# A change to a kernel

A Trainium2 kernel in Tile for eight cores. Each change is traced through the code before it is run; then its result is given, and at the end why.

## The inputs

From the reference program:

~~~python
D_MODEL = 1024
BATCH = 1
SEQ = 256
DEPTH = 1
RG_WIDTH = D_MODEL
RG_BLOCKS = 8
RG_CONV = 4
RG_C = 8.0
SG_WIDTH = D_MODEL
SG_GROUPS = 8
SG_CHUNK = 128
ATT_HEADS = 8
HEAD_DIM = D_MODEL // ATT_HEADS
ATT_WIDTH = ATT_HEADS * HEAD_DIM
MOBA_BLOCK = 256
MOBA_TOPK = 3
Q_CHUNK = 16
D_FF = 3 * D_MODEL
FFN_CONV = 3
LN_EPS = 1e-5
DEEPNORM_ALPHA = (2 * DEPTH) ** 0.25
DEEPNORM_BETA = (8 * DEPTH) ** -0.25
NEG = -1e30
IN_WIDTHS = (RG_WIDTH, RG_WIDTH, SG_WIDTH, SG_WIDTH, ATT_WIDTH, ATT_WIDTH, ATT_WIDTH,
             D_MODEL, D_MODEL, D_MODEL)
D_IN = sum(IN_WIDTHS)
IN_SPLITS = tuple(sum(IN_WIDTHS[:i]) for i in range(1, len(IN_WIDTHS)))
kernel_name = "hybrid_rglru_gmlp_moba_deepnorm"
_first_inputs = setup_float32
_narrow_inputs = setup_float32
~~~

The reference program's inputs, by name, type and shape, before any split over the cores:

~~~text
x: bfloat16 [1, 256, 1024]
w_in: bfloat16 [1, 1024, 10240]
conv_rg_w: bfloat16 [1, 4, 1024]
conv_rg_b: bfloat16 [1, 1024]
w_rgate: bfloat16 [1, 8, 128, 128]
b_rgate: bfloat16 [1, 1024]
w_igate: bfloat16 [1, 8, 128, 128]
b_igate: bfloat16 [1, 1024]
lru_lambda: bfloat16 [1, 1024]
sgu_ln_g: bfloat16 [1, 1024]
sgu_ln_b: bfloat16 [1, 1024]
w_spatial: bfloat16 [1, 8, 128, 128]
b_spatial: bfloat16 [1, 8, 128]
w_out: bfloat16 [1, 1024, 1024]
ln_mix_g: bfloat16 [1, 1024]
ln_mix_b: bfloat16 [1, 1024]
w_ffn_up: bfloat16 [1, 1024, 6144]
conv_ffn_w: bfloat16 [1, 3, 3072]
conv_ffn_b: bfloat16 [1, 3072]
w_ffn_down: bfloat16 [1, 3072, 1024]
ln_ffn_g: bfloat16 [1, 1024]
ln_ffn_b: bfloat16 [1, 1024]
~~~

## The kernel

This version passes the check below.

~~~python
from concourse import bass, mybir
F32 = mybir.dt.float32
F32R = mybir.dt.float32r
BF = mybir.dt.bfloat16
ACT = mybir.ActivationFunctionType
OP = mybir.AluOpType
GROUPS = [list(range(8))]
ALPHA = 2.0 ** 0.25
EPS = 1e-5
SCALE = 128.0 ** -0.5
NEG = -1e30
SV, Q, K, AX, V, SU, AG, GA, GS, GM = 3, 4, 5, 0, 6, 2, 1, 7, 8, 9
LOAD_ORDER = (SV, AX, Q, K, V, SU, AG, GA, GS, GM)
def input_shard_spec():
    ax = ("core_a", "core_b", "hbm")
    return {
        "w_rgate": (None, ax, None, None),
        "w_igate": (None, ax, None, None),
        "w_spatial": (None, ax, None, None),
        "b_spatial": (None, ax, None),
        "conv_rg_w": (None, None, ax),
        "conv_rg_b": (None, ax),
        "b_rgate": (None, ax),
        "b_igate": (None, ax),
        "lru_lambda": (None, ax),
        "sgu_ln_g": (None, ax),
        "sgu_ln_b": (None, ax),
        "w_out": (None, None, ax),
        "conv_ffn_w": (None, None, ax),
        "conv_ffn_b": (None, ax),
        "w_ffn_down": (None, ax, None),
    }
def kernel(tc, ins, outs):
    nc = tc.nc
    E = mybir.EngineType
    with (
        tc.sbuf_pool(name="sb", bufs=1) as sb,
        tc.psum_pool(name="pp", bufs=1) as pp,
    ):
        def P(n, shape=(128, 512), dt=F32):
            return pp.tile(list(shape), dt, name=f"P{n}", tag=f"P{n}")
        def S(name, shape, dt=BF):
            return sb.tile(list(shape), dt, name=name, tag=name)
        stat_all = S("stat_all", [128, 8, 12], F32)
        mer_all = [S(f"mer_all{i}", [128, 8, 128]) for i in range(2)]
        z_all = [S("z_all0", [128, 8, 130]), S("z_all1", [128, 8, 128])]
        zst_all = [S(f"zst_all{i}", [128, 9, 2], F32) for i in range(2)]
        zr_all = S("zr_all", [128, 2, 128])
        rc = [S(f"rc{j}", [128, n]) for j, n in enumerate((1028, 514, 516))]
        fin_all = [S(f"fin_all{i}", [64, 8, 256]) for i in range(2)]
        with tc.collective(
            replica_groups=GROUPS,
            shared_outs=[t[:] for t in (stat_all, *mer_all, zr_all, *rc, *fin_all)]
            + [t[:, 0:8] for t in zst_all]
            + [t[:, :, 0:128] for t in z_all],
            sems=17,
        ) as cc:
            with tc.manual_schedule(engines={E.PE, E.Activation, E.DVE, E.Pool, E.SP}):
                body(tc, nc, ins, outs, cc, cc.sems, P, S, stat_all, mer_all, z_all, zst_all, zr_all, rc, fin_all)
def body(tc, nc, ins, outs, cc, sem, P, S, stat_all, mer_all, z_all, zst_all, zr_all, rc, fin_all):
    ins = {k: v[:] for k, v in ins.items()}
    ve, sc, gp, pe, sy = nc.vector, nc.scalar, nc.gpsimd, nc.tensor, nc.sync
    AXX = mybir.AxisListType.X
    def bcast(dst, src, s, pat, kind="repeat", **kw):
        return cc.remote_dma_broadcast_einops(dst, src, remote_sem=s, **{kind: pat}, **kw)
    x_sb = S("x_sb", [128, 2, 1024])
    xin = ins["x"][0].rearrange("(i p) c -> p i c", p=128)
    sy.dma_start(out=x_sb[:, 0], in_=xin[:, 0])
    sc.dma_start(out=x_sb[:, 1], in_=xin[:, 1])
    pid_s = sy.partition_id()
    win = ins["w_in"][0].rearrange("(k p) (g c) -> p k g c", p=128, g=10)
    w = {g: S(f"w{g}", [128, 8, 128]) for g in LOAD_ORDER}
    def after(inst, *earlier):
        for e in earlier:
            tc.add_manual_dep(inst.ins, e.ins.name, mybir.DependencyInfo(
                mybir.DependencyClass.Sync, mybir.DependencyReason.DATA), reason="load order")
    def load_w(g, *earlier):
        if g in LOAD_ORDER[-2:]:
            for ks in (slice(0, 6), slice(6, 8)):
                sy.dma_start(out=w[g][:, ks], in_=win[:, ks, g, bass.ds(pid_s * 128, 128)])
            return
        after(sy.dma_start(out=w[g][:], in_=win[:, :, g, bass.ds(pid_s * 128, 128)]), *earlier)
    vecA = S("vecA", [5, 128])
    vecB = S("vecB", [3, 128])
    vec2 = S("vec2", [30, 128])
    wri = S("wri", [128, 2, 128])
    sc.dma_start(out=vecA[4:5], in_=ins["lru_lambda"])
    sc.dma_start(out=vecA[0:4], in_=ins["conv_rg_w"][0])
    for g in LOAD_ORDER[:3]:
        load_w(g)
    wsrc = S("wsrc", [128, 512])
    ve.memset(wsrc[:], 0.0)
    ident = S("ident", [128, 128])
    ve.memset(ident[:], 1.0)
    gp.affine_select(out=ident[:], in_=ident[:], pattern=[[-1, 128]], compare_op=OP.is_equal,
                     fill=0.0, base=0, channel_multiplier=1)
    gp.dma_start(out=vecB[0:1, :], in_=ins["conv_rg_b"])
    gp.dma_start(out=vecB[1:2, :], in_=ins["b_rgate"])
    gp.dma_start(out=vecB[2:3, :], in_=ins["b_igate"])
    gp.dma_start(out=wri[:, 0], in_=ins["w_rgate"][0, 0])
    gp.dma_start(out=wri[:, 1], in_=ins["w_igate"][0, 0])
    cmask = S("cmask", [128, 128])
    ve.memset(cmask[:], 0.0)
    gp.affine_select(out=cmask[:], in_=cmask[:], pattern=[[-1, 128]], compare_op=OP.is_ge,
                     fill=NEG, base=0, channel_multiplier=1)
    triu = S("triu", [128, 128])
    ve.memset(triu[:], 1.0)
    gp.affine_select(out=triu[:], in_=triu[:], pattern=[[1, 128]], compare_op=OP.is_ge,
                     fill=0.0, base=0, channel_multiplier=-1)
    wsp = S("wsp", [128, 128])
    gp.dma_start(out=wsp[:], in_=ins["w_spatial"][0, 0])
    bs_row = S("bs_row", [1, 128])
    gp.dma_start(out=bs_row[:], in_=ins["b_spatial"][0])
    gp.dma_start(out=vec2[28:29, :], in_=ins["sgu_ln_g"])
    gp.dma_start(out=vec2[29:30, :], in_=ins["sgu_ln_b"])
    gp.dma_start(out=vec2[0:9, :], in_=ins["conv_ffn_w"][0].rearrange("t (m c) -> (t m) c", c=128))
    gp.dma_start(out=vec2[9:12, :], in_=ins["conv_ffn_b"].rearrange("o (m c) -> (o m) c", c=128))
    gp.dma_start(out=vec2[12:20, :], in_=ins["ln_mix_g"].rearrange("o (m c) -> (o m) c", c=128))
    gp.dma_start(out=vec2[20:28, :], in_=ins["ln_mix_b"].rearrange("o (m c) -> (o m) c", c=128))
    scr = S("scr", [128, 1], F32)
    one = S("one", [128, 1], F32)
    ve.memset(one[:], 0.5)
    def table(f):
        sc.activation(scr[:], one[:], f)
    table(ACT.Softplus)
    def warm(n, bank=7):
        ps = P(bank)
        for _ in range(n):
            pe.matmul(ps[:], wsrc[:, 0:128], wsrc[:], start=True, stop=True)
    warm(6)
    ones_r = S("ones_r", [1, 128])
    ve.memset(ones_r[:], 1.0)
    ones_m = S("ones_m", [128, 128])
    ve.memset(ones_m[:], 1.0)
    mhalf = S("mhalf", [128, 1], F32)
    ve.memset(mhalf[:], -0.5)
    xpad = S("xpad", [128, 259])
    ve.memset(xpad[:, 0:3], 0.0)
    hpad = S("hpad", [128, 3, 258])
    ve.memset(hpad[:, :, 0:2], 0.0)
    sel = S("sel", [128, 4, 16, 4])
    ve.memset(sel[:], 0.0)
    inv = S("inv", [128, 1])
    ve.memset(inv[:], 1.0 / 1024)
    epsc = S("epsc", [128, 1], F32)
    ve.memset(epsc[:], EPS)
    for i in range(2):
        ve.memset(zst_all[i][:, 8, 0:1], 0.0)
        ve.memset(zst_all[i][:, 8, 1:2], EPS)
    sbc = S("sbc", [128, 3, 128])
    cm = [S(f"cm{i}", [128, 128]) for i in range(2)]
    for t in (sbc, *cm):
        gp.memset(t[:], 0.0)
    gbp = S("gbp", [128, 8, 128])
    gp.memset(gbp[:], 0.0)
    pid_v = ve.partition_id()
    identf = S("identf", [128, 128], F32)
    ve.tensor_copy(identf[:], ident[:])
    identr = S("identr", [128, 128], F32R)
    ve.tensor_copy(identr[:], ident[:])
    s16 = S("s16", [128, 16])
    with nc.allow_low_precision("exact 0/1 sums"):
        ve.tensor_reduce(s16[:], ident[:].rearrange("p (r t) -> p t r", t=16), AXX, OP.add)
    for q in range(4):
        ve.tensor_copy(sel[:, q, :, q], s16[:])
    b16 = S("b16", [128, 16], F32)
    ve.tensor_reduce(b16[:], ident[:].rearrange("p (h t q) -> p t h q", h=2, q=4), mybir.AxisListType.XY, OP.add)
    blk = S("blk", [128, 2, 16, 4])
    ve.tensor_scalar(blk[:].rearrange("p h t q -> p t h q"), b16[:].unsqueeze(2).unsqueeze(3).broadcast_to([128, 16, 2, 4]),
                     1.0 / 1024, None, OP.mult)
    selm = S("selm", [128, 2, 16, 4])
    ve.tensor_scalar(selm[:].rearrange("p h t q -> p t h q"), s16[:].unsqueeze(2).unsqueeze(3).broadcast_to([128, 16, 2, 4]),
                     -1.0 / 1024, None, OP.mult)
    selo = S("selo", [128, 8, 16], F32R)
    ve.tensor_copy(selo[:], identf[:, bass.ds(pid_v * 16, 16)].unsqueeze(1).broadcast_to([128, 8, 16]))
    selh = S("selh", [128, 2, 16, 4])
    for h in range(2):
        ve.tensor_copy(selh[:, h], ident[:].rearrange("p (q h t) -> p h t q", q=4, h=2)[:, h])
    oneh8 = S("oneh8", [8, 8, 16])
    ve.tensor_copy(oneh8[:], ident[0:8, 0:8].unsqueeze(2).broadcast_to([8, 8, 16]))
    oneh = S("oneh", [8, 2, 16, 4])
    ve.tensor_copy(oneh[:].rearrange("p h t q -> p h q t"),
                   ident[0:8, 0:8].rearrange("p (q h) -> p h q", h=2).unsqueeze(3).broadcast_to([8, 2, 4, 16]))
    xT = S("xT", [128, 8, 256])
    for i in range(2):
        tp = P(i, [128, 8, 128], BF)
        for k in range(8):
            pe.transpose(tp[:, k], x_sb[:, i, k * 128:(k + 1) * 128], ident[:])
        xt_done = ve.tensor_copy(xT[:, 0:4, i * 128:(i + 1) * 128], tp[:, 0:4])
        sc.copy(xT[:, 4:8, i * 128:(i + 1) * 128], tp[:, 4:8])
    load_w(LOAD_ORDER[3], xt_done)
    load_w(LOAD_ORDER[4])
    row8 = S("row8", [8, 4, 128])
    for n, nm in enumerate(("ln_mix_g", "ln_mix_b", "ln_ffn_g", "ln_ffn_b")):
        sy.dma_start(out=row8[:, n], in_=ins[nm].rearrange("o (r c) -> (o r) c", r=8))
    vA = P(2, [128, 6], BF)
    pe.transpose(vA[:, 0:5], vecA[:], ident[0:5, 0:5])
    vca = S("vca", [128, 5], F32)
    ve.tensor_copy(vca[:], vA[:, 0:5])
    sp = S("sp", [128, 1], F32)
    sc.activation(sp[:], vca[:, 4:5], ACT.Softplus, scale=-1.0)
    table(ACT.Gelu_apprx_tanh)
    sp4 = S("sp4", [128, 2], F32)
    ve.tensor_scalar(sp4[:, 0:1], sp[:], 4.0, None, OP.mult)
    ve.tensor_scalar(sp4[:, 1:2], sp[:], -4.0, None, OP.mult)
    dg = S("dg", [128, 4, 128])
    for k in range(4):
        ve.tensor_scalar(dg[:, k], ident[:], vca[:, k:k + 1], None, OP.mult)
    def proj(g, bank):
        ps = P(bank, [128, 256])
        for k in range(8):
            pe.matmul(ps[:], w[g][:, k], xT[:, k], start=(k == 0), stop=(k == 7))
        return ps
    def proj_tok(g, bank):
        ps = P(bank, [128, 2, 128])
        for i in range(2):
            for k in range(8):
                pe.matmul(ps[:, i], xT[:, k, i * 128:(i + 1) * 128], w[g][:, k], start=(k == 0), stop=(k == 7))
        return ps
    svps = proj_tok(SV, 6)
    sv = S("sv", [128, 2, 128], F32)
    sc.activation(sv[:], svps[:], ACT.Gelu_apprx_tanh)
    table(ACT.Exp)
    stat = S("stat", [128, 12], F32)
    for i in range(2):
        st_done = ve.bn_stats(stat[:, i * 6:(i + 1) * 6], sv[:, i])
    for g in LOAD_ORDER[5:]:
        load_w(g, *((st_done,) if g == LOAD_ORDER[5] else ()))
    inc = bcast(stat_all[:], stat[:], sem[0], "R p f -> S p R f")
    cc.wait_inc(sem[0], inc, acquire=[stat_all[:]])
    warm(2)
    ps = proj(AX, 4)
    ve.tensor_copy(xpad[:, 3:259], ps[:])
    vB = P(2, [128, 4], BF)
    pe.transpose(vB[:, 0:3], vecB[:], ident[0:3, 0:3])
    warm(1)
    cps = P(5, [128, 256])
    for k in range(4):
        pe.matmul(cps[:], dg[:, k], xpad[:, k:k + 256], start=(k == 0), stop=(k == 3))
    vcb = S("vcb", [128, 3], F32)
    ve.tensor_copy(vcb[:], vB[:, 0:3])
    xc = S("xc", [128, 256])
    ve.tensor_scalar(xc[:], cps[:], vcb[:, 0:1], None, OP.add)
    hb = S("hb", [128, 2], F32)
    ve.tensor_scalar(hb[:], vcb[:, 1:3], 0.5, None, OP.mult)
    ps = proj(Q, 0)
    qT = S("qT", [128, 256])
    sc.mul(qT[:], ps[:], SCALE)
    rg = P(6, [128, 2, 256])
    for j in range(2):
        pe.matmul(rg[:, j], wri[:, j], xc[:], start=True, stop=True)
    th = S("th", [128, 2, 256], F32)
    for j in range(2):
        sc.activation(th[:, j], rg[:, j], ACT.Tanh, bias=hb[:, j:j + 1], scale=0.5)
    a_t = S("a_t", [128, 256], F32)
    sc.activation(a_t[:], th[:, 0], ACT.Exp, bias=sp4[:, 1:2], scale=sp4[:, 1:2])
    tz = S("tz", [128, 256], F32)
    sc.activation(tz[:], th[:, 0], ACT.Tanh, bias=sp4[:, 0:1], scale=sp4[:, 0:1])
    wps = P(2, [128, 128], BF)
    pe.transpose(wps[:], wsp[:], ident[:])
    wT = S("wT", [128, 128])
    ve.tensor_mul(wT[:], wps[:], triu[:])
    ax_own = S("ax_own", [128, 256], F32)
    ve.tensor_scalar(ax_own[:].unsqueeze(1), xT[:, bass.ds(pid_v, 1), :], ALPHA, None, OP.mult)
    ps = proj(K, 1)
    kT = S("kT", [128, 256])
    ve.tensor_copy(kT[:], ps[:])
    ix = S("ix", [128, 256], F32)
    ve.scalar_tensor_tensor(ix[:], th[:, 1], 1.0, xc[:], OP.add, OP.mult)
    rps = P(3, [128, 2, 128])
    pe.matmul(rps[:, 0], ones_m[:], wT[:], start=True, stop=True)
    pe.matmul(rps[:, 1], ones_r[:], bs_row[:], start=True, stop=True)
    lgs = []
    for i in range(2):
        n = 128 * (i + 1)
        lg = P((2, 4)[i], [128, 256])
        pe.matmul(lg[:, n - 128:n], ident[:], cmask[:], start=True, stop=False, skip_group_check=True)
        lgs.append(lg)
    for i in range(2):
        n = 128 * (i + 1)
        if i:
            pe.matmul(lgs[i][:, 0:128], qT[:, 128:256], kT[:, 0:128], start=False, stop=False, skip_group_check=True)
        pe.matmul(lgs[i][:, n - 128:n], qT[:, i * 128:(i + 1) * 128], kT[:, n - 128:n], start=False, stop=True,
                  skip_group_check=True)
    nmax = S("nmax", [128, 2], F32)
    rsum = S("rsum", [128, 2], F32)
    rinv = S("rinv", [128, 2], F32)
    p = [S(f"p{i}", [128, 128 * (i + 1)]) for i in range(2)]
    pn = [S(f"pn{i}", [128, 128 * (i + 1)]) for i in range(2)]
    asq = S("asq", [128, 256], F32)
    om = S("om", [128, 256], F32)
    for i in range(2):
        n = 128 * (i + 1)
        ve.tensor_reduce(nmax[:, i:i + 1], lgs[i][:, 0:n], AXX, OP.max, negate=True)
        if i == 0:
            ve.tensor_mul(asq[:], a_t[:], a_t[:])
        else:
            ve.scalar_tensor_tensor(om[:], asq[:], 1.0, tz[:], OP.add, OP.mult)
        sc.activation(p[i][:], lgs[i][:, 0:n], ACT.Exp, bias=nmax[:, i:i + 1], accum_out=rsum[:, i:i + 1])
        if i == 0:
            bsb = S("bsb", [128, 128], F32)
            sc.copy(bsb[:], rps[:, 1])
    sq = S("sq", [128, 256], F32)
    table(ACT.Sqrt)
    sc.activation(sq[:], om[:], ACT.Sqrt)
    table(ACT.Gelu_apprx_tanh)
    mv = S("mv", [128, 2, 2], F32)
    sview = stat_all[:].rearrange("p r (i s) -> p i r s", i=2)
    for i in range(2):
        ve.bn_aggr(mv[:, i], sview[:, i])
    ve.tensor_scalar(mv[:, :, 1], mv[:, :, 1], EPS, None, OP.add)
    rs = S("rs", [128, 2], F32)
    gp.tensor_tensor(rs[:], mv[:, :, 1], mhalf[:].broadcast_to([128, 2]), OP.pow)
    for i in range(2):
        ve.reciprocal(rinv[:, i:i + 1], rsum[:, i:i + 1])
        ve.tensor_scalar(pn[i][:], p[i][:], rinv[:, i:i + 1], None, OP.mult)
    ps = proj_tok(V, 5)
    v_sb = S("v_sb", [128, 2, 128])
    ve.tensor_copy(v_sb[:], ps[:])
    supS = proj(SU, 0)
    su = S("su", [128, 256])
    sc.activation(su[:], supS[:], ACT.Gelu_apprx_tanh)
    tps = P(1, [128, 3, 128], BF)
    pT = S("pT", [128, 3, 128])
    for blkno, (i, j) in enumerate(((0, 0), (1, 0), (1, 1))):
        pe.transpose(tps[:, blkno], pn[i][:, j * 128:(j + 1) * 128], ident[:])
    ve.tensor_copy(pT[:], tps[:])
    vn = S("vn", [128, 2, 128])
    for i in range(2):
        ve.tensor_scalar(vn[:, i], sv[:, i], mv[:, i, 0:1], rs[:, i:i + 1], OP.subtract, OP.mult)
    u_t = S("u_t", [128, 256], F32)
    ve.tensor_mul(u_t[:], sq[:], ix[:])
    h_t = S("h_t", [128, 256], F32)
    ve.tensor_tensor_scan(h_t[:], a_t[:], u_t[:], 0.0, OP.mult, OP.add)
    vps2 = P(4, [128, 30], BF)
    pe.transpose(vps2[:], vec2[:], ident[0:30, 0:30])
    vc2 = S("vc2", [128, 30], F32)
    ve.tensor_copy(vc2[:], vps2[:])
    gp.tensor_copy(gbp[:, :, 0], vc2[:, 12:20])
    gp.tensor_copy(gbp[:, :, 1], vc2[:, 20:28])
    agps = proj(AG, 7)
    ga = S("ga", [128, 256])
    sc.activation(ga[:], agps[:], ACT.Gelu_apprx_tanh)
    rsb = S("rsb", [128, 128], F32)
    ve.scalar_tensor_tensor(rsb[:], rps[:, 0], vc2[:, 29:30], bsb[:], OP.mult, OP.add)
    yps = P(2, [128, 256])
    pe.matmul(yps[:, 0:128], v_sb[:, 0], pT[:, 0], start=True, stop=True)
    pe.matmul(yps[:, 128:256], v_sb[:, 0], pT[:, 1], start=True, stop=False)
    pe.matmul(yps[:, 128:256], v_sb[:, 1], pT[:, 2], start=False, stop=True)
    sps = P(6, [128, 256])
    for i in range(2):
        pe.matmul(sps[:, i * 128:(i + 1) * 128], vn[:, i], wT[:], start=True, stop=True)
    ym = S("ym", [128, 256])
    sc.copy(ym[:], yps[:])
    ya = S("ya", [128, 256])
    ve.scalar_tensor_tensor(ya[:], h_t[:], 0.5, ga[:], OP.mult, OP.mult)
    ys = S("ys", [128, 2, 128])
    for i in range(2):
        ve.scalar_tensor_tensor(ys[:, i], sps[:, i * 128:(i + 1) * 128], vc2[:, 28:29], rsb[:], OP.mult, OP.add)
    gaps = proj(GA, 1)
    tgA = S("tgA", [128, 256])
    sc.activation(tgA[:], gaps[:], ACT.Tanh, scale=0.5)
    mA = S("mA", [128, 256])
    ve.scalar_tensor_tensor(mA[:], tgA[:], 1.0, ya[:], OP.add, OP.mult)
    ys2 = S("ys2", [128, 256])
    ve.tensor_mul(ys2[:], ys[:].rearrange("p i c -> p (i c)"), su[:])
    may = S("may", [128, 256])
    ve.tensor_add(may[:], mA[:], ym[:])
    gsps = proj(GS, 4)
    tgS = S("tgS", [128, 256])
    sc.activation(tgS[:], gsps[:], ACT.Tanh, scale=0.5)
    mS = S("mS", [128, 256])
    m01 = S("m01", [128, 256])
    half = lambda t, i: t[:, i * 128:(i + 1) * 128]
    tgM = S("tgM", [128, 256])
    mM = S("mM", [128, 256])
    mer = S("mer", [128, 256])
    incs = []
    gmps = [P((0, 3)[i], [128, 128]) for i in range(2)]
    for i in range(2):
        for k in range(8):
            pe.matmul(gmps[i][:], w[GM][:, k], xT[:, k, i * 128:(i + 1) * 128], start=(k == 0), stop=(k == 7))
    for i in range(2):
        ve.scalar_tensor_tensor(half(mS, i), half(tgS, i), 1.0, half(ys2, i), OP.add, OP.mult)
        sc.activation(half(tgM, i), gmps[i][:], ACT.Tanh, scale=0.5)
        add = lambda: ve.tensor_add(half(m01, i), half(may, i), half(mS, i))
        if i == 0:
            add()
        ve.tensor_mul(half(mM, i), half(tgM, i), half(ym, i))
        if i == 1:
            add()
        mer_done = ve.tensor_add(half(mer, i), half(m01, i), half(mM, i))
        for o, t, s_ in (((mer_all[0][:, :, 0:64], mer[:, 0:64], sem[1]), (mer_all[0][:, :, 64:128], mer[:, 64:128], sem[15]))
                         if i == 0 else ((mer_all[1][:], half(mer, 1), sem[2]),)):
            incs.append((s_, bcast(o, t, s_, "R (a j) f -> S (R a) j f", sizes={"j": 8}), o))
    for s_, inc, o in incs:
        cc.wait_inc(s_, inc, acquire=[o])
    rows = {}
    rmix = P(5, [128, 2, 128])
    pe.matmul(rmix[:], oneh8[:].rearrange("p r t -> p (r t)"), row8[:, 0:2], start=True, stop=True)
    rffn = P(6, [128, 2, 128])
    pe.matmul(rffn[:], oneh[:].rearrange("p h t q -> p (h t q)"), row8[:, 2:4], start=True, stop=True)
    wo = S("wo", [128, 8, 128])
    sy.dma_start(out=wo[:], in_=ins["w_out"][0].rearrange("(p j) c -> p j c", j=8))
    wup = S("wup", [128, 2, 8, 384])
    wupd = ins["w_ffn_up"][0].rearrange("(k p) (g c) -> p g k c", p=128, g=2)
    def load_up(g, k0, k1, *earlier):
        after(sy.dma_start(out=wup[:, g, k0:k1], in_=wupd[:, g, k0:k1, bass.ds(pid_s * 384, 384)]), *earlier)
    for k in (0, 2, 4):
        load_up(0, k, k + 2)
    load_up(0, 6, 7)
    load_up(0, 7, 8, mer_done)
    for ps, n, nm, f in ((rmix, 0, "ln_mix_g", 1.0), (rmix, 1, "ln_mix_b", ALPHA),
                         (rffn, 0, "ln_ffn_g", 1.0), (rffn, 1, "ln_ffn_b", 1.0)):
        rows[nm] = S("row_" + nm, [128, 128], F32)
        sc.mul(rows[nm][:], ps[:, n], f)
    dgf = S("dgf", [128, 3, 128])
    for t in range(3):
        sc.activation(dgf[:, t], ident[:], ACT.Copy, scale=vc2[:, 3 * t + 2:3 * t + 3])
    ve.tensor_copy(z_all[0][:, :, 128], vc2[:, 12:20])
    ve.tensor_copy(z_all[0][:, :, 129], vc2[:, 20:28])
    rowps = P(5, [128, 384])
    def rows_g(ks):
        for k in ks:
            pe.matmul(rowps[:], gbp[:, k], wup[:, 0, k], start=(k == 0), stop=(k == 7))
    g_own = S("g_own", [128, 2], F32)
    ve.tensor_copy(g_own[:, 0:1], vc2[:, bass.ds(pid_v + 12, 1)])
    ve.tensor_scalar(g_own[:, 1:2], g_own[:, 0:1], 0.5, None, OP.mult)
    axg = S("axg", [128, 256], F32)
    ve.tensor_scalar(axg[:], ax_own[:], g_own[:, 0:1], None, OP.mult)
    warm(2)
    rows_g(range(0, 3))
    mps = [P(i, [128, 128]) for i in (0, 7, 1)]
    z = S("z", [128, 256])
    gz = S("gz", [128, 256])
    zsq = S("zsq", [128, 256])
    zst = S("zst", [128, 2, 2], F32)
    incs = [0, 0]
    parts = ((0, slice(0, 64), z_all[0][:, :, 0:64], sem[3]), (0, slice(64, 128), z_all[0][:, :, 64:128], sem[16]),
             (1, slice(128, 256), z_all[1][:], sem[4]))
    z_done = []
    def mix(n):
        i, c, o, s_ = parts[n]
        d = slice(c.start - 128 * i, c.stop - 128 * i)
        for k in range(8):
            pe.matmul(mps[n][:, 0:d.stop - d.start], wo[:, k], mer_all[i][:, k, d], start=(k == 0), stop=(k == 7))
    def share(n):
        i, c, o, s_ = parts[n]
        m = mps[n][:, 0:c.stop - c.start]
        z_done.append(ve.scalar_tensor_tensor(gz[:, c], m, g_own[:, 1:2], axg[:, c], OP.mult, OP.add))
        incz.append((s_, bcast(o, gz[:, c], s_, "R p f -> S p R f"), o))
        ve.scalar_tensor_tensor(z[:, c], m, 0.5, ax_own[:, c], OP.mult, OP.add)
    def moments_z(i):
        zps = P(2 + i, [128, 2])
        for j, t in enumerate((z, zsq)):
            pe.matmul(zps[:, j:j + 1], half(t, i), inv[:], start=True, stop=True)
        sc.copy(zst[:, i], zps[:])
        incs[i] = bcast(zst_all[i][:, 0:8], zst[:, i], sem[9 + i], "R p f -> S p R f")
    incz = []
    for n in range(2):
        mix(n)
        share(n)
    ve.tensor_mul(half(zsq, 0), half(z, 0), half(z, 0))
    rows_g((3, 4))
    mix(2)
    moments_z(0)
    share(2)
    zsq_done = ve.tensor_mul(half(zsq, 1), half(z, 1), half(z, 1))
    load_up(1, 0, 1, z_done[0])
    load_up(1, 1, 3, zsq_done)
    load_up(1, 3, 6)
    load_up(1, 6, 8)
    wd = S("wd", [128, 3, 1024])
    wdd = ins["w_ffn_down"][0].rearrange("(k p) c -> p k c", p=128)
    sy.dma_start(out=wd[:, 0], in_=wdd[:, 0])
    sy.dma_start(out=wd[:, 1:3], in_=wdd[:, 1:3])
    for s_, inc, o in incz:
        cc.wait_inc(s_, inc, acquire=[o])
    cols = (130, 128)
    G = [P(2 * i, [128, 3, 128]) for i in range(2)]
    U = [None] * 2
    fold = [S(f"fold{g}", [128, 3, 128]) for g in range(2)]
    def up_quarter(q, ks):
        c = slice(q * 64, q * 64 + 64)
        for k in ks:
            for mi in range(3):
                pe.matmul(G[0][:, mi, c], wup[:, 0, k, mi * 128:(mi + 1) * 128], z_all[0][:, k, c],
                          start=(q == 0 and k == 0 and mi == 0), stop=False, skip_group_check=True)
    def up(g, i, mis=range(3), ks=range(8)):
        if g and U[i] is None:
            U[i] = P(2 * i + 1, [128, 3, cols[i]])
        for mi in mis:
            for k in ks:
                pe.matmul((G, U)[g][i][:, mi], wup[:, g, k, mi * 128:(mi + 1) * 128], z_all[i][:, k, 0:(cols[i] if g else 128)],
                          start=(mi == 0 and k == 0), stop=False, skip_group_check=True)
    def rows_a():
        ve.tensor_copy(sbc[:, :, 0:2], U[0][:, :, 128:130])
    def rows_b():
        rp = P(7, [128, 3, 128], BF)
        for mi in range(3):
            pe.transpose(rp[:, mi], sbc[:, mi], ident[:])
        sc.copy(fold[1][:], rp[:])
    mr = S("mr", [128, 2, 128])
    rstd = S("rstd", [128, 2, 128], F32)
    def close(g, i):
        for mi in range(3):
            pe.matmul((G, U)[g][i][:, mi, 0:128], fold[g][:, mi], mr[:, i], start=False, stop=True,
                      skip_group_check=True)
    sm = S("sm", [128, 2, 2], F32)
    nr = S("nr", [128, 2, 2], F32)
    nrr = S("nrr", [128, 2, 2], F32R)
    var = S("var", [128, 2, 1], F32)
    cr = S("cr", [128, 2, 128], F32R)
    def stats_a(i):
        ve.tensor_reduce(sm[:, i], zst_all[i][:].rearrange("p r s -> p s r"), AXX, OP.add)
        ve.scalar_tensor_tensor(var[:, i], sm[:, i, 0:1], sm[:, i, 0:1], sm[:, i, 1:2], OP.mult, OP.subtract, reverse1=True)
        gp.tensor_tensor(nr[:, i, 1:2], var[:, i], mhalf[:], OP.pow)
        ve.tensor_scalar(nr[:, i, 0:1], sm[:, i, 0:1], -1.0, None, OP.mult)
        ve.tensor_copy(cm[i][:, 0:1], nr[:, i, 0:1])
    def stats_b(i):
        ve.tensor_copy(cr[:, i], nr[:, i, 1:2].broadcast_to([128, 128]))
        ve.tensor_mul(cm[i][:, 1:2], var[:, i], nr[:, i, 1:2])
    def stats_c(i):
        bp = P(7, [128, 128])
        pe.matmul(bp[:], cr[:, i], identr[:], start=True, stop=True)
        bm = P(4, [128, 128])
        pe.matmul(bm[:], cm[i][:], ident[:], start=True, stop=True)
        ve.tensor_copy(rstd[:, i], bp[:])
        sc.copy(mr[:, i], bm[:])
    yos = S("yo", [128, 2, 128])
    ysum = S("ysum", [128, 2])
    ost = S("ost", [128, 2, 2], F32)
    yt = S("yt", [128, 2, 128], F32)
    osp = [None]
    def own_p():
        osp[0] = P(6, [128, 2, 2])
        pe.matmul(osp[0][:], selo[:].rearrange("p r t -> p (r t)"), nrr[:], start=True, stop=True)
    def own_a():
        cc.wait_inc(sem[11], inczr, acquire=[zr_all[:]])
        ve.tensor_copy(ost[:], osp[0][:])
        ve.tensor_scalar(ost[:, :, 1], ost[:, :, 1], ALPHA, None, OP.mult)
    def own_b1(i):
        ve.scalar_tensor_tensor(yt[:, i], rows["ln_mix_g"][:], ost[:, i, 0:1], zr_all[:, i], OP.mult, OP.add)
    def own_b2(i):
        with nc.allow_low_precision("row sum rounded for the PE"):
            ve.scalar_tensor_tensor(yos[:, i], yt[:, i], ost[:, i, 1:2], rows["ln_mix_b"][:], OP.mult, OP.add,
                                    accum_out=ysum[:, i:i + 1])
    act = S("act", [128, 3, 2, 128])
    ge = S("ge", [128, 2, 3, 128])
    rb = lambda i: rstd[:, i].unsqueeze(1).broadcast_to([128, 3, 128])
    def pad(i):
        ve.tensor_mul(hpad[:, :, 2 + i * 128:130 + i * 128], G[i][:, :, 0:128], rb(i))
    ct = S("ct", [128, 2, 3, 128], F32)
    cvp = [None] * 2
    def tap0(i, mi):
        sc.activation(ct[:, i, mi], hpad[:, mi, i * 128:i * 128 + 128], ACT.Copy, scale=vc2[:, mi:mi + 1])
    def taps_pe(i, mi):
        cvp[i] = P(4, [128, 128])
        for t in range(3):
            pe.matmul(cvp[i][:], dgf[:, t], hpad[:, mi, t + i * 128:t + i * 128 + 128], start=(t == 0), stop=(t == 2))
    def tap(i, mi, t):
        ve.scalar_tensor_tensor(
            ct[:, i, mi], hpad[:, mi, t + i * 128:t + i * 128 + 128], vc2[:, t * 3 + mi:t * 3 + mi + 1],
            ct[:, i, mi], OP.mult, OP.add)
    def gelu(i, mi):
        sc.activation(ge[:, i, mi], cvp[i][:] if cvp[i] is not None and mi == 2 else ct[:, i, mi], ACT.Gelu_apprx_tanh, bias=vc2[:, 9 + mi:10 + mi])
    def mul_up(i, mis=(2, 0, 1)):
        for mi in mis:
            ve.tensor_mul(act[:, mi, i], U[i][:, mi, 0:128], ge[:, i, mi])
    up_quarter(0, range(0, 7))
    moments_z(1)
    for i in range(2):
        cc.wait_inc(sem[9 + i], incs[i], acquire=[zst_all[i][:, 0:8]])
    rows_g((5, 6))
    up_quarter(1, range(0, 7))
    rows_g((7,))
    sc.copy(fold[0][:].rearrange("p m c -> p (m c)"), rowps[:])
    for q in range(2):
        up_quarter(q, (7,))
    stats_a(0)
    stats_b(0)
    stats_a(1)
    zrow = S("zrow", [128, 2, 128])
    ztp = P(6, [128, 2, 128], BF)
    for i in range(2):
        pe.transpose(ztp[:, i], half(gz, i), ident[:])
    sc.copy(zrow[:], ztp[:])
    inczr = bcast(zr_all[:], zrow[:], sem[11], "R (S t) i c -> S (R t) i c", kind="rearrange")
    up(0, 1, (0,), range(0, 3))
    stats_c(0)
    up(0, 1, (0,), range(3, 8))
    up(0, 1, (1,), range(0, 4))
    close(0, 0)
    stats_b(1)
    gp.tensor_copy(nrr[:], nr[:])
    pad(0)
    up(0, 1, (1,), range(4, 8))
    stats_c(1)
    up(0, 1, (2,))
    close(0, 1)
    own_p()
    for mi in range(3):
        tap0(0, mi)
    tap(0, 0, 1)
    pad(1)
    for ks in (range(0, 3), range(3, 6), range(6, 8)):
        up(1, 0, range(3), ks)
    tap0(1, 0)
    tap0(1, 1)
    tap(0, 1, 1)
    tap(0, 0, 2)
    tap(0, 2, 1)
    tap(0, 1, 2)
    rows_a()
    tap(0, 2, 2)
    tap(1, 0, 1)
    tap(1, 1, 1)
    gelu(0, 0)
    gelu(0, 1)
    gelu(0, 2)
    tap(1, 0, 2)
    tap(1, 1, 2)
    up(1, 1, (0,), range(0, 2))
    taps_pe(1, 2)
    up(1, 1, (0,), range(2, 8))
    rows_b()
    gelu(1, 2)
    gelu(1, 0)
    gelu(1, 1)
    table(ACT.Sqrt)
    up(1, 1, (1,))
    up(1, 1, (2,), range(0, 3))
    close(1, 0)
    mul_up(0, (0, 1, 2))
    up(1, 1, (2,), range(3, 8))
    close(1, 1)
    mul_up(1, (2, 0, 1))
    part = [S(f"part{j}", [128, n]) for j, n in enumerate((1028, 514, 516))]
    for j in (0, 2):
        gp.memset(part[j][:, (1027, 0, 515)[j]:(1028, 0, 516)[j]], 0.0)
    ones_w = S("ones_w", [128, 512])
    gp.memset(ones_w[:], 1.0)
    incs = [None] * 3
    def send(j):
        sm_ = sem[(5, 6, 12)[j]]
        incs[j] = bcast(rc[j][:], part[j][:], sm_, "R (S t) c -> S (R t) c", kind="rearrange")
    def down(i, b, j, c0, kk, q0, n, eng):
        ps = P(b, [128, n * 128])
        order = ((0, 1, 2), (2, 0, 1))[i]
        for mi in order:
            rhs = wd[:, mi].rearrange("p (q k c) -> p k q c", q=4, k=2)[:, kk, q0:q0 + n]
            pe.matmul(ps[:], act[:, mi, i], rhs, start=(mi == order[0]), stop=(mi == order[2]))
        o = part[j][:, c0:c0 + n * 128]
        e = (1024, 512, 512)[j] + nsum[j]
        nsum[j] += 1
        with nc.allow_low_precision("sums travel with the rounded partial results"):
            if eng is ve:
                ve.scalar_tensor_tensor(o, ps[:], nr[:, i, 1:2], ones_w[:, 0:n * 128], OP.mult, OP.mult,
                                        accum_out=part[j][:, e:e + 1])
            else:
                sc.activation(o, ps[:], ACT.Copy, scale=nr[:, i, 1:2], accum_out=part[j][:, e:e + 1])
    nsum = [0] * 3
    own_a()
    own_b1(0)
    own_b1(1)
    own_b2(0)
    down(0, 0, 0, 0, 0, 0, 4, sc)
    down(0, 1, 0, 512, 1, 0, 3, ve)
    down(0, 7, 0, 896, 1, 3, 1, sc)
    send(0)
    down(1, 2, 1, 0, 1, 0, 2, sc)
    down(1, 3, 1, 256, 1, 2, 2, ve)
    send(1)
    down(1, 5, 2, 0, 0, 0, 2, sc)
    down(1, 6, 2, 256, 0, 2, 1, ve)
    down(1, 1, 2, 384, 0, 3, 1, ve)
    send(2)
    own_b2(1)
    od = outs[0][0].rearrange("(i r t) (q c) -> i (t q) r c", i=2, r=8, q=4)
    fos = [P((0, 4)[i], [128, 128]) for i in range(2)]
    finc = [[], []]
    sdv = [S(f"sdv{i}", [128, 1], F32) for i in range(2)]
    nm = [S(f"nm{i}", [128, 1], F32) for i in range(2)]
    ssq = [S(f"ssq{i}", [128, 1]) for i in range(2)]
    n2 = [S(f"n2{i}", [128, 128], F32) for i in range(2)]
    fin = [S(f"fin{i}", [128, 128]) for i in range(2)]
    m2s = [P((7, 2)[i], [128, 2]) for i in range(2)]
    def two(i, c, m, rhs, **kw):
        for h in range(2):
            pe.matmul(m2s[i][h * 64:(h + 1) * 64, c:c + 1], m[:, h].rearrange("p t q -> p (t q)"), rhs,
                      tile_position=(0, 64 * h), skip_group_check=True, **kw)
    def moments(i):
        two(i, 0, selm, ysum[:, i:i + 1], start=True, stop=False)
    def arrive(j):
        cc.wait_inc(sem[(5, 6, 12)[j]], incs[j], acquire=[rc[j][:]])
    def mean(i, j):
        c = (1024, 512, 512)[j]
        for e in range(nsum[j]):
            two(i, 0, selm, rc[j][:, c + e:c + e + 1], start=False, stop=(j != 1 and e == nsum[j] - 1))
        if j != 1:
            ve.tensor_copy(nm[i][:], m2s[i][:, 0:1])
    open_ = set()
    def first(i, h):
        new = (i, h) not in open_
        open_.add((i, h))
        return new
    def residual(i):
        for h in range(2):
            pe.matmul(fos[i][h * 64:(h + 1) * 64], selh[:, h].rearrange("p t q -> p (t q)"), yos[:, i],
                      start=first(i, h), stop=False, tile_position=(0, 64 * h), skip_group_check=True)
    def gather(i, j, c0, h, qs=range(4)):
        o = fos[i][h * 64:(h + 1) * 64]
        for q in qs:
            pe.matmul(o, sel[:, q].rearrange("p t q -> p (t q)"), rc[j][:, c0 + q * 128:c0 + q * 128 + 128],
                      start=first(i, h), stop=(q == 3), tile_position=(0, 64 * h), skip_group_check=True)
    def norm_a(i):
        fsq = S(f"fsq{i}", [128, 128])
        with nc.allow_low_precision("sum of squares rounded for the PE"):
            sc.activation(fsq[:], fos[i][:], ACT.Square, bias=nm[i][:], accum_out=ssq[i][:])
    def norm_b(i):
        two(i, 1, blk, ssq[i][:], start=False, stop=True)
        sc.activation(sdv[i][:], m2s[i][:, 1:2], ACT.Sqrt, bias=epsc[:])
    def norm_c(i):
        ve.scalar_tensor_tensor(n2[i][:], fos[i][:], nm[i][:], rows["ln_ffn_g"][:], OP.add, OP.mult)
    def norm_d(i):
        ve.reciprocal(sdv[i][:], sdv[i][:])
        ve.scalar_tensor_tensor(fin[i][:], n2[i][:], sdv[i][:], rows["ln_ffn_b"][:], OP.mult, OP.add)
        for j in range(2):
            o = fin_all[i][j * 32:(j + 1) * 32]
            sm_ = sem[(7, 8, 13, 14)[2 * i + j]]
            inc = 0
            for h in range(2):
                p0 = h * 64 + j * 32
                inc += bcast(o[:, :, h * 128:(h + 1) * 128], fin[i][p0:p0 + 32], sm_, "R p f -> S p R f")
            finc[i].append((sm_, inc, o))
    moments(0)
    residual(0)
    arrive(0)
    mean(0, 0)
    gather(0, 0, 0, 0)
    gather(0, 0, 512, 1)
    norm_a(0)
    norm_c(0)
    moments(1)
    residual(1)
    arrive(1)
    gather(1, 1, 0, 1)
    mean(1, 1)
    arrive(2)
    mean(1, 2)
    gather(1, 2, 0, 0, range(0, 3))
    norm_b(0)
    gather(1, 2, 0, 0, range(3, 4))
    norm_a(1)
    norm_b(1)
    norm_d(0)
    norm_c(1)
    norm_d(1)
    for i in range(2):
        for j, (sm_, inc, o) in enumerate(finc[i]):
            cc.wait_inc(sm_, inc, acquire=[o])
            (sc if j else sy).dma_start(out=od[i][j * 32:(j + 1) * 32], in_=o)
~~~

## The check

Each version is built for the chip and then run in the instruction-level simulator with its race detector on. The run must end, and the outputs must be finite and agree with the reference within bounds. A version can fail by a data race, a semaphore race, a deadlock, NaN or inf, wrong values, a read of memory that it has not written, or a refusal by the build. The simulator fills memory that was never written with NaN and refuses most reads of bytes that still belong to an earlier tile. Tile gives a tile its slot at its first write; tiles of one tag take their slots in the order in which the code first writes them, while other ready work may be reordered; a deadlock over slots is found when the kernel is built.

## Change 1, to the kernel above

~~~diff
--- before.py
+++ after.py
@@ -414,9 +414,6 @@
                          (rffn, 0, "ln_ffn_g", 1.0), (rffn, 1, "ln_ffn_b", 1.0)):
         rows[nm] = S("row_" + nm, [128, 128], F32)
         sc.mul(rows[nm][:], ps[:, n], f)
-    dgf = S("dgf", [128, 3, 128])
-    for t in range(3):
-        sc.activation(dgf[:, t], ident[:], ACT.Copy, scale=vc2[:, 3 * t + 2:3 * t + 3])
     ve.tensor_copy(z_all[0][:, :, 128], vc2[:, 12:20])
     ve.tensor_copy(z_all[0][:, :, 129], vc2[:, 20:28])
     rowps = P(5, [128, 384])
@@ -464,6 +461,7 @@
     rows_g((3, 4))
     mix(2)
     moments_z(0)
+    rows_g((5,))
     share(2)
     zsq_done = ve.tensor_mul(half(zsq, 1), half(z, 1), half(z, 1))
     load_up(1, 0, 1, z_done[0])
@@ -551,27 +549,28 @@
     def pad(i):
         ve.tensor_mul(hpad[:, :, 2 + i * 128:130 + i * 128], G[i][:, :, 0:128], rb(i))
     ct = S("ct", [128, 2, 3, 128], F32)
-    cvp = [None] * 2
     def tap0(i, mi):
         sc.activation(ct[:, i, mi], hpad[:, mi, i * 128:i * 128 + 128], ACT.Copy, scale=vc2[:, mi:mi + 1])
-    def taps_pe(i, mi):
-        cvp[i] = P(4, [128, 128])
-        for t in range(3):
-            pe.matmul(cvp[i][:], dgf[:, t], hpad[:, mi, t + i * 128:t + i * 128 + 128], start=(t == 0), stop=(t == 2))
+    def taps_gp(i, mi):
+        x = lambda t: hpad[:, mi, t + i * 128:t + i * 128 + 128]
+        wt = lambda t: vc2[:, t * 3 + mi:t * 3 + mi + 1]
+        gp.tensor_scalar(ct[:, i, mi], x(0), wt(0), None, OP.mult)
+        for t in (1, 2):
+            gp.scalar_tensor_tensor(ct[:, i, mi], x(t), wt(t), ct[:, i, mi], OP.mult, OP.add)
     def tap(i, mi, t):
         ve.scalar_tensor_tensor(
             ct[:, i, mi], hpad[:, mi, t + i * 128:t + i * 128 + 128], vc2[:, t * 3 + mi:t * 3 + mi + 1],
             ct[:, i, mi], OP.mult, OP.add)
     def gelu(i, mi):
-        sc.activation(ge[:, i, mi], cvp[i][:] if cvp[i] is not None and mi == 2 else ct[:, i, mi], ACT.Gelu_apprx_tanh, bias=vc2[:, 9 + mi:10 + mi])
+        sc.activation(ge[:, i, mi], ct[:, i, mi], ACT.Gelu_apprx_tanh, bias=vc2[:, 9 + mi:10 + mi])
     def mul_up(i, mis=(2, 0, 1)):
         for mi in mis:
             ve.tensor_mul(act[:, mi, i], U[i][:, mi, 0:128], ge[:, i, mi])
     up_quarter(0, range(0, 7))
+    rows_g((6,))
     moments_z(1)
     for i in range(2):
         cc.wait_inc(sem[9 + i], incs[i], acquire=[zst_all[i][:, 0:8]])
-    rows_g((5, 6))
     up_quarter(1, range(0, 7))
     rows_g((7,))
     sc.copy(fold[0][:].rearrange("p m c -> p (m c)"), rowps[:])
@@ -603,6 +602,7 @@
         tap0(0, mi)
     tap(0, 0, 1)
     pad(1)
+    taps_gp(1, 2)
     for ks in (range(0, 3), range(3, 6), range(6, 8)):
         up(1, 0, range(3), ks)
     tap0(1, 0)
@@ -617,22 +617,21 @@
     tap(1, 1, 1)
     gelu(0, 0)
     gelu(0, 1)
-    gelu(0, 2)
     tap(1, 0, 2)
     tap(1, 1, 2)
-    up(1, 1, (0,), range(0, 2))
-    taps_pe(1, 2)
-    up(1, 1, (0,), range(2, 8))
+    up(1, 1, (0,), range(0, 4))
     rows_b()
+    up(1, 1, (0,), range(4, 8))
+    gelu(0, 2)
     gelu(1, 2)
     gelu(1, 0)
     gelu(1, 1)
     table(ACT.Sqrt)
-    up(1, 1, (1,))
-    up(1, 1, (2,), range(0, 3))
+    up(1, 1, (1,), range(0, 6))
     close(1, 0)
     mul_up(0, (0, 1, 2))
-    up(1, 1, (2,), range(3, 8))
+    up(1, 1, (1,), range(6, 8))
+    up(1, 1, (2,))
     close(1, 1)
     mul_up(1, (2, 0, 1))
     part = [S(f"part{j}", [128, n]) for j, n in enumerate((1028, 514, 516))]
~~~

### Trace

1. The hunks, in order.
- Hunk 1 deletes `dgf` (SBUF [128,3,128] bf16) and its three ACT writes from `ident` and `vc2`.
- Hunk 2 adds `rows_g((5,))` after `moments_z(0)`: PE, bank tag P5, `gbp[:, 5]`, `wup[:, 0, 5]`.
- Hunk 3 deletes `cvp` and `taps_pe` (tag P4), and adds `taps_gp`, which works on Pool over `hpad`, `vc2` and `ct`. `gelu` now always reads `ct`. `rows_g((5, 6))` becomes `rows_g((6,))` before `moments_z(1)`.
- Hunk 4 calls `taps_gp(1, 2)` after `pad(1)`.
- Hunk 5 moves `gelu(0, 2)`, splits `up(1, 1, ...)` differently around `rows_b()` and `close(1, 0)`, and drops `taps_pe(1, 2)`.

2. Does anything still read `dgf` or `cvp`? The only reader of `dgf` was `pe.matmul(cvp[i][:], dgf[:, t], ...)`, and the only reader of `cvp` was the old conditional in `gelu`. Both are gone. `dg`, used by the first convolution, is a different tile and remains. No wait or semaphore belonged to these lines. The names close, and SBUF use falls by 768 bytes per partition.

3. The `rowps` accumulation. `rowps = P(5, [128, 384])` is 1536 bytes, inside one bank. The trips are now k = 0,1,2; then 3,4; then 5; then 6; then 7. `start=(k == 0)` fires once and `stop=(k == 7)` is last, so each k is added exactly once.
Could another `start` clear its bits in between? The Trainium skill's PSUM page limits a first matmul's clearing to the bank it writes and the quadrants it covers. The interposed matmuls go to `mps` (banks 0, 7, 1), `zps` (2, 3) and G[0] (bank 0). None is bank 5.

4. Data for the earlier trips. k=5 needs `wup[:, 0, 5]`, written by the loop `for k in (0, 2, 4): load_up(0, k, k + 2)`, whose last trip covers 4 and 5. k=6 needs `load_up(0, 6, 7)`. Both loads are traced before the matmuls and carry no added dependency. `gbp` columns 0 and 1 come from the two `gp.tensor_copy` lines, and the rest from `gp.memset(gbp[:], 0.0)`.
Can PE now hold back a message that the loads need? `load_up(0, 7, 8, mer_done)` is on SP behind these loads, and `mer_done` is a DVE result from before mixing. The later `load_up(1, 0, 1, z_done[0])` waits on `share(0)`, which precedes k=5. `zsq_done` follows `share(2)`, whose `mix(2)` precedes k=5 on PE. No cycle appears; k=5 waits only on a load ahead of those in SP order.

5. `moments_z(1)` now sits behind k=6. It sends `zst` on `sem[10]`, and all cores wait for that in `stats_a(1)`. k=6 waits on a local load only, so no core's send depends on a remote receipt through this edit. In `up_quarter(0, range(0, 7))`, which already precedes the send, k=6 of the same `wup` is read, so `rows_g((6,))` adds no new wait on data.

6. What does `taps_gp(1, 2)` touch? i=1, mi=2.
- t=0: `hpad[:, 2, 128:256]`, scalar `vc2[:, 2:3]`, output `ct[:, 1, 2]`.
- t=1: `hpad[:, 2, 129:257]`, scalar `vc2[:, 5:6]`.
- t=2: `hpad[:, 2, 130:258]`, scalar `vc2[:, 8:9]`.
`hpad` has 258 columns, so the last read ends exactly at the boundary. Columns 2..129 come from `pad(0)` and 130..257 from `pad(1)`, both ahead of the call. `vc2` holds 30 columns, and rows 0..8 of `vec2` are `conv_ffn_w` in (t m) order, so t*3+mi is the right weight. The deleted `dgf[:, t]` used 3*t+2, the same columns. No unwritten bytes are read.

7. Pool's legality. The skill says GpSimd cannot touch PSUM, so are all operands SBUF? `hpad`, `ct` and `vc2` are all allocated by `S`. The input is bf16, the scalar fp32 [128,1], and the output fp32. All operands start at partition 0 and span 128, and element alignment holds: odd bf16 columns are at 2-byte multiples.
Is `scalar_tensor_tensor` with a pointer scalar accepted on Pool? The skill describes GPSIMD as able to run elementwise work, slower than VectorE, and names `tensor_tensor` for it, but it does not say whether this particular form is accepted. The printed code has Pool doing `tensor_tensor`, `tensor_copy`, `memset` and `affine_select`, but not this one. This stays a residual refusal risk, with no line showing refusal.

8. In-place chaining on Pool. t=1 reads `ct[:, 1, 2]` written by t=0. The GPSIMD page warns that consecutive Pool instructions are no barrier between Q7 cores. Here each partition is read by the core that wrote it, and Tile tracks the read-after-write on the tile and emits waits. Input and output patterns of `ct` coincide exactly, so no element is overwritten before its own read. `ct[:, 1, 2]` is written by no one else: `tap0(1, ...)` and `tap(1, ...)` take mi 0 and 1 only. No race.

9. Readers. `gelu(1, 2)` reads `ct[:, 1, 2]` on ACT after three Pool instructions traced earlier; Tile orders it. `gelu(0, 2)` reads `ct[:, 0, 2]`, made by `tap0(0, 2)`, `tap(0, 2, 1)` and `tap(0, 2, 2)`. All three remain ahead in the text. `table(ACT.Sqrt)` still follows all six gelus.

10. Does Pool order create a cycle? Before the taps, Pool has the pows and `gp.tensor_copy(nrr[:], nr[:])`; after them come the `part` and `ones_w` memsets. The taps wait on `pad(1)` on DVE, which needs `close(0, 1)` on PE and `rstd[:, 1]`. Those need `stats_c(1)`, which needs the earlier pow. Every dependency points backwards in the text. If the remote broadcasts use Pool's queue, `send(0)` is after the taps and `inczr` before, so the sends are not inverted. `ones_w` is used only in `down`, traced later.

11. Re-split `up(1, 1)`. U[1] is `P(3, [128, 3, 128])`. mi=0: k 0..3, then 4..7; mi=1: 0..5, then 6..7; mi=2: 0..7. That is 24 products, each once. `start=(mi == 0 and k == 0)` fires only in the first call. `close(1, 0)` in the middle writes U[0] in bank 1, so it clears nothing in bank 3. `close(1, 1)` follows the last k.

12. `rows_b()` and slots. It takes tag P7 after `bp` of `stats_c(1)`, which is released by `ve.tensor_copy(rstd[:, i], bp[:])`. It reads `sbc`, filled by `rows_a()` from U[0] columns 128..129; all k of `up(1, 0, ...)` are ahead on PE.
ACT now runs gelu(0,0), gelu(0,1), the `fold[1]` copy, gelu(0,2), gelu(1,2). `close(1, 0)` needs `fold[1]`, which no longer sits behind gelu(0,2). DVE's `mul_up(0, ...)` waits on the close and the gelus. ACT's wait for the taps is satisfied by Pool, which waits on neither. No circle forms.

13. Tag P4 without `cvp`: `bm`, `bm`, then `fos[1]`. The last `bm` is released by `sc.copy(mr[:, i], bm[:])`. One link fewer tightens nothing. On values, fp32 multiply-adds replace PE sums with bf16-rounded weights held in `dgf`; `vc2` came from bf16 data, so the products are equivalent up to rounding.

14. Weighing. Ordering, bytes, slots and accumulation all close. The riskiest new access is Pool's read and rewrite of `ct[:, 1, 2]`, closed by `pad(1)` preceding it and by Tile's tracked edge to `gelu(1, 2)`. What remains is acceptance of the fused Pool form, which no printed line refutes. The forecast is that the version passes, with a build refusal as the leading alternative.

Verdict before the run: it passes the check (chance of passing: 70 in 100).

### Result

The version was refused by the build.

~~~text
ValueError: I-807: Engine Pool is invalid for TensorScalarPtr instruction. Must be DVE. A scalar_tensor_tensor runs only on the Vector engine (DVE), and the compiler refuses the program. Use nc.vector.scalar_tensor_tensor
~~~

## Trying a fix

The message refuses a TensorScalarPtr on Pool and names its source form, `scalar_tensor_tensor`, which runs only on DVE. Change 1 added `gp.scalar_tensor_tensor` inside `taps_gp`, run for t = 1 and t = 2 by the one call `taps_gp(1, 2)`. Step 7 left exactly this form open. Every other printed `scalar_tensor_tensor` is issued on `ve`, so the slip has no second place. A repair has to supply both multiply-adds in forms that Pool takes. Splitting each into a `gp.tensor_scalar` product and a `gp.tensor_tensor` sum keeps the taps on Pool; moving them to `ve`, as the message proposes, would give up the change's aim. The sentence about the form does not condemn the `gp.tensor_scalar` at t = 0, so that line stays.

~~~diff
--- before.py
+++ after.py
@@ -555,7 +555,9 @@
         x = lambda t: hpad[:, mi, t + i * 128:t + i * 128 + 128]
         wt = lambda t: vc2[:, t * 3 + mi:t * 3 + mi + 1]
+        prod = S("prod", [128, 128], F32)
         gp.tensor_scalar(ct[:, i, mi], x(0), wt(0), None, OP.mult)
         for t in (1, 2):
-            gp.scalar_tensor_tensor(ct[:, i, mi], x(t), wt(t), ct[:, i, mi], OP.mult, OP.add)
+            gp.tensor_scalar(prod[:], x(t), wt(t), None, OP.mult)
+            gp.tensor_tensor(ct[:, i, mi], ct[:, i, mi], prod[:], OP.add)
     def tap(i, mi, t):
         ve.scalar_tensor_tensor(
~~~

No `scalar_tensor_tensor` is left on Pool. `prod` takes 512 bytes per partition against the 768 that `dgf` gave back. Its second write waits for the first sum, and each Q7 core reads only its own partitions; the products and sums stay fp32. Pool now issues five instructions for the taps, none with a new dependency outside them. The main risk is that `tensor_scalar` with a pointer scalar is also refused, since the message names TensorScalarPtr; the sentence about the form speaks against that. Chance of passing: 82 in 100.

The patched version passed the check.

The run confirms that Pool takes `gp.tensor_scalar` with a `vc2` pointer scalar and the separate `gp.tensor_tensor` add, and that the values stay within bounds in the simulator; the patched version was not run on a chip. The patch cures the fault and keeps the taps on Pool. It gives up the fused form: five Pool instructions instead of three, and 512 more bytes per partition for `prod`.

## Why change 1 failed

The rule that decides the case is one of engine and instruction form, and it comes from the message: the fused `scalar_tensor_tensor` exists only on the Vector engine. Before the change nothing asked Pool for it. `taps_pe` summed these taps on PE, and `tap` issued the fused form on `ve`. The build stops with an error; no ordering, slot or value is involved.

On a chip. The build refuses this version, so no program exists and nothing reaches a chip.

The trace in hindsight. Step 7 went wrong. It asked the right question, "Is `scalar_tensor_tensor` with a pointer scalar accepted on Pool?", found that no printed Pool call used that form, and still left it as "a residual refusal risk, with no line showing refusal". Step 14 then forecast a pass on that absence.

The printed code offered a strong hint, not a proof: every `scalar_tensor_tensor` in the passing kernel is on `ve`, while Pool's arithmetic is only `gp.tensor_tensor`. The rule itself had to be known.

Step 12 lists the `fold[1]` copy between gelu(0,1) and gelu(0,2), which is the text's order and holds. Step 13's claim that the fp32 taps match up to rounding could not be run for the failing version; the patched version, with the same slices and weights as in step 6, agreed with the reference within bounds.

To carry over. When a change moves an instruction to another engine, check that this exact instruction form exists there; here multiply and add as separate Pool instructions are accepted, while the fused `scalar_tensor_tensor` is Vector-only.
